# A change to a kernel

A Trainium2 kernel in raw Bass. Each change is traced through the code before it is run; then its result is given, and at the end why.

## The inputs

From the reference program:

~~~python
D_MODEL = 1024
BATCH = 1
SEQ = 256
DEPTH = 2
N_MIXERS = 2
N_MAMBA = (DEPTH + 1) // 2
N_MOBA = DEPTH // 2
SSM_EXPAND = 2
SSM_D_INNER = SSM_EXPAND * D_MODEL
SSM_HEAD_DIM = 64
SSM_HEADS = SSM_D_INNER // SSM_HEAD_DIM
SSM_GROUPS = 8
SSM_HEADS_PER_GROUP = SSM_HEADS // SSM_GROUPS
SSM_STATE = 128
SSM_CONV = 4
SSM_CHUNK = 256
SSM_CONV_DIM = SSM_D_INNER + 2 * SSM_GROUPS * SSM_STATE
SSM_IN_DIM = SSM_D_INNER + SSM_CONV_DIM + SSM_HEADS
ATTN_HEAD_DIM = 64
ATTN_HEADS = D_MODEL // ATTN_HEAD_DIM
MOBA_BLOCK = 256
MOBA_TOPK = 3
MOBA_Q_CHUNK = 16
ALIBI_MAX_BIAS = 8.0
D_FF = 2816
RMS_EPS = 1e-6
N_CONV_LAYERS = (DEPTH + N_MIXERS - 1) // N_MIXERS
N_NSA_LAYERS = DEPTH // N_MIXERS
CONV_WIDTH = 31
N_HEADS = 16
HEAD_DIM = 64
N_KV = 4
GROUP = N_HEADS // N_KV
ROT_DIM = HEAD_DIM // 4
ROPE_THETA = 500000.0
CMP_LEN = 32
CMP_STRIDE = 16
CMP_HIDDEN = 256
SEL_LEN = 64
SEL_TOPK = 16
WINDOW = 512
Q_BLOCK = 128
FFN_CONV_WIDTH = 3
EPS = 1e-6
PROJ_COLS = sum(PROJ_SIZES)
def setup_inputs(seed=0):
    out = dict(first_inputs(seed))
    for name, value in second_inputs(seed + 1).items():
        if name != "x":
            out[name + "_2"] = value
    return out
def setup_inputs(seed=0):
    import zlib
    import numpy as np
    out = dict(_drawn_inputs(seed))
    spreads = {}
    factors = {'ssm_conv_b': 6.036,
     'ssm_d': 4.882,
     'ssm_norm_w': 2.967,
     'conv_b_pw1_2': 3.838,
     'conv_ln_b_2': 4.021,
     'nsa_q_norm_2': 8.0,
     'nsa_kc_norm_2': 8.0,
     'nsa_ks_norm_2': 8.0,
     'nsa_kw_norm_2': 8.0,
     'nsa_pe_k_2': 8.0,
     'ffn_b_dw_2': 4.318}
    for name, (base, spread) in spreads.items():
        noise = np.random.default_rng([zlib.crc32(name.encode()), seed]).standard_normal(out[name].shape)
        drawn = base * np.exp(spread * noise) if base else spread * noise
        out[name] = __import__('jax').numpy.asarray(drawn.astype(out[name].dtype))
    for name, factor in factors.items():
        out[name] = (out[name] * factor).astype(out[name].dtype)
    return out
~~~

## The kernel

This version passes the check below. Parts that the changes do not touch are left out, as marked.

~~~python
from contextlib import ExitStack
import numpy as np
import concourse.bass as bass
from concourse import mybir
F32 = mybir.dt.float32
BF16 = mybir.dt.bfloat16
F32R = mybir.dt.float32r
ALU = mybir.AluOpType
ACT = mybir.ActivationFunctionType
AX_X = mybir.AxisListType.X
P = 128
L = 256
D = 1024
KD = D // P
FF = 2816
NF = FF // P
PAIRS = NF // 2
INNER = 2048
KI = INNER // P
# ... lines 20 to 23 left out
HD = 64
NB = 3
NCMP = 15
EPS = 1e-6
TRI = L + P
SLOT = 2048
RING = 6
# ... lines 31 to 40 left out
LAYERS = [("ffn0", FSLOTS), ("ssm", 24 + 8), ("ffn1", FSLOTS), ("ffn2", FSLOTS), ("moba", 12 + 4),
          ("ffn3", FSLOTS), ("conf", 8 + 4), ("cffn0", FSLOTS), ("nsa", 10 + 4 + 4), ("cffn1", FSLOTS)]
# ... lines 43 to 50 left out
for _name, _n in [("norm_g", 6 * KD), ("mod_b", 6 * 24), ("conv_w", 4 * 32), ("conv_b", 32),
# ... lines 52 to 54 left out
                  ("kw_norm", 1), ("pe_k", 16), ("pe_v", 16), ("ffn_dw", 2 * 3 * NF), ("ffn_db", 2 * NF)]:
# ... lines 56 to 66 left out
def constants():
    con = np.zeros((P, NCON), np.float32)
    def put(name, a):
        con[:a.shape[0], CON[name]:CON[name] + a.shape[1]] = a
    i = np.arange(P)
    t = np.arange(L)
    put("ident", np.eye(P))
    put("block", (i[:, None] // HD == i[None, :] // HD).astype(np.float32))
    tri = [(s0 + i[:, None] <= t[None, :]).astype(np.float32) for s0 in (0, P)]
    put("tri", np.concatenate([tri[0], tri[1][:, P:]], 1))
    sq = np.concatenate([1 - tri[0], (1 - tri[1])[:, P:]], 1) * np.float32(-1e30)
    put("mask_sq", sq)
    ok = np.concatenate([i[:, None] >= i[None, :], P + i[:, None] >= t[None, :]], 1)
    put("mask_qk", np.where(ok, 0.0, -1e30))
    dist = np.concatenate([i[None, :] - i[:, None], t[None, :] - (P + i[:, None])], 1)
    put("dist", np.where(ok, dist, -1e30))
    end = np.arange(32) * 16 + 31
    seen = np.concatenate([(end[None, :] <= q0 + i[:, None]) & (np.arange(32) < NCMP)[None, :] for q0 in (0, P)], 1)
    put("cmp_add", np.where(seen, 0.0, -1e30))
    put("cmp_one", seen.astype(np.float32))
    inv = (np.float32(500000.0) ** (-np.arange(8, dtype=np.float32) * np.float32(2.0 / 16))).astype(np.float32)
    ang = (t.astype(np.float32)[None, :] * inv[:, None]).astype(np.float32).astype(np.float64)
    cos, sin, rope = np.ones((P, L)), np.zeros((P, L)), np.zeros((P, P))
    for h in (0, HD):
        for half in (0, 8):
            cos[h + half:h + half + 8] = np.cos(ang)
            sin[h + half:h + half + 8] = np.sin(ang)
# ... lines 94 to 99 left out
    for par in (0, 1):
        put(f"pick{par}", (i[:, None] == par * HD + i[None, :] % HD).astype(np.float32))
# ... lines 102 to 104 left out
        self.eng, self.sem, self.n, self.off = eng, sem, 0, 0
    def link(self, ins, behind=0):
# ... lines 107 to 109 left out
def build(nc, x_in, c_in, vec_in, small_in, con_in, mod_in, w_in, out):
    with ExitStack() as ctx:
        def sb(name, shape, dt=F32):
            return ctx.enter_context(nc.sbuf_tensor(name, shape, dt))
        def sem(name):
            return ctx.enter_context(nc.semaphore(name))
# ... lines 116 to 124 left out
        h_at = nc.sbuf_base
# ... lines 126 to 133 left out
        ARENA = 24000
        arena_at = nc.sbuf_base
        arena = sb("arena", [P, ARENA])
        def part(at, *shape):
            n = int(np.prod(shape))
            assert at + n <= ARENA
            v = arena[:, at:at + n]
            if len(shape) == 2:
                return v.rearrange("p (a b) -> p a b", a=shape[0])
            if len(shape) == 3:
                return v.rearrange("p (a b c) -> p a b c", a=shape[0], b=shape[1])
            return v
# ... lines 146 to 156 stand in the diff
        row = rstd[:, L:2 * L]
        H_lo = nc.alloc_sbuf_tensor_at("H_lo", [P, KD, L], F32R, offset=h_at)
        SPLIT_AT = [ARENA - 2 * SLOT * i for i in (1, 2, 3)]
        w_hi = [rounded(f"w_hi{i}", a, SLOT) for i, a in enumerate(SPLIT_AT)]
        w_lo = [rounded(f"w_lo{i}", a + SLOT, SLOT) for i, a in enumerate(SPLIT_AT)]
        Xp = part(SPLIT_AT[1], KD, LS)
        Z = part(0, KI, L)
        XBC = part(KI * L, 2 * KI, L)
        Z_lo = rounded("Z_lo", 0, KI, L)
        Z_hi = rounded("Z_hi", KI * L, KI, L)
        at = 3 * KI * L
        cum_r = rounded("cum_r", at, TRI)
        sel_r = rounded("sel_r", at + TRI, SH)
        id_bf = nc.alloc_sbuf_tensor_at("id_bf", [P, P], BF16, offset=arena_at + 4 * (at + TRI + SH))
        mask_bf = nc.alloc_sbuf_tensor_at("mask_bf", [P, P], BF16, offset=arena_at + 4 * (at + TRI + 3 * SH))
        at += TRI + 5 * SH
        dtT = part(at, 2, SH)
        dta = part(at + 2 * SH, 2, 4 * SH)
        nacT = part(at + 10 * SH, 2, SH)
        soft = part(at + 12 * SH, 4, 2, SH)
        negA = part(at + 20 * SH, SH)
        at += 21 * SH
        H_hi_ssm = rounded("H_hi_ssm", at, KD, L)
        XT = part(at, 2, INNER)
        assert at + KD * L <= SPLIT_AT[1]
        dtw_hi = rounded("dtw_hi", 11200, KD, SH)
        dtw_lo = rounded("dtw_lo", 11456, KD, SH)
        WBUF = 3
        BARE = 3
        Wd = part(at + 2 * INNER, WBUF, 2, TRI)
        assert at + 2 * INNER + WBUF * 2 * TRI <= SPLIT_AT[0]
        YBUF = 4
        HALF = SLOT // 2
# ... lines 190 to 200 left out
        def pairs_of(at, n):
            return part(at, n, 2, TRI)
# ... lines 203 to 205 left out
        HR = nc.alloc_sbuf_tensor_at("HR", [P, KD * L + 2 * L], F32, offset=h_at)
# ... lines 207 to 211 left out
        O_hi = rounded("O_hi", 2048, KD, L)
        O_lo = rounded("O_lo", 6144, KD, L)
        H_hi_moba = rounded("H_hi_moba", 6144, KD, L)
        Hm_lo = rounded("Hm_lo", 3760, KD, LS)
# ... lines 216 to 228 left out
        H_hi_nsa = rounded("H_hi_nsa", 6144, KD, L)
        wgl_hi = rounded("wgl_hi", 4096, KD, 48)
        wgl_lo = rounded("wgl_lo", 4096 + KD * 48, KD, 48)
# ... lines 232 to 239 left out
        def spare(at, *shape):
            n = int(np.prod(shape))
            v = mflat[:, at:at + n]
            return v.rearrange("p (a b) -> p a b", a=shape[0]) if len(shape) == 2 else v
# ... lines 244 to 254 left out
        CV_hi = rounded("CV_hi", 0, KD, L)
        CV_lo = rounded("CV_lo", 5120 + L + 160, KD, L)
# ... lines 257 to 277 left out
        CONV_POOL, PRODS = ((1, 0), (3, 0), (5, DVE_TAPS[5])), 6
        prod = part(5120 + L, PRODS, L)
# ... lines 280 to 283 left out
        for n, (m, t0) in enumerate(CONV_POOL):
            PRODUCTS += [(n, m, tap, tap - t0) for tap in range(t0, 31)]
        used = []
        for n, (_, t0) in enumerate(CONV_POOL):
# ... lines 288 to 290 left out
        acc = ctx.enter_context(nc.psum_tensor("acc", [P, 4, 512], F32))
        gu = ctx.enter_context(nc.psum_tensor("gu", [P, 4, 512], F32))
        up, stat, misc = gu[:, 0:2, :], gu[:, 2, :], gu[:, 3, :]
        bare_at = [gu[:, 0:2, 0:LS], acc[:, 0:2, 0:LS], acc[:, 2:4, 0:LS]]
# ... lines 295 to 343 left out
        aux_v = sem("aux_v")
        aux_s = sem("aux_s")
        bc_ready = sem("bc_ready")
        cb_ready = sem("cb_ready")
        sel_ready = sem("sel_ready")
        xt_used = sem("xt_used")
        zg_ready = sem("zg_ready")
# ... lines 351 to 356 stand in the diff
        w_ready = sem("w_ready")
        y_done = sem("y_done")
        y_free = sem("y_free")
        score_ready = sem("score_ready")
        mask_done = sem("mask_done")
        max_ready = sem("max_ready")
        pexp_ready = sem("pexp_ready")
# ... lines 364 to 430 left out
        TURN = {"ffn0": 0, "ssm": 0, "ffn1": 2, "ffn2": 2, "moba": 2, "ffn3": 0, "conf": 0, "cffn0": 0, "nsa": 0, "cffn1": 2}
        TURN_AT = {AT_SLOT[name]: turn for name, turn in TURN.items()}
        FFNS = ("ffn0", "ffn1", "ffn2", "ffn3", "cffn0", "cffn1")
        SQ_AT = dict(zip(FFNS, (0, 2 * KD, 3 * KD, 5 * KD, 8 * KD, 10 * KD + 6)))
        FREE_AT = dict(zip(FFNS, (0, NF + 24, 2 * NF + 24, 3 * NF + 36, 4 * NF + 36, 5 * NF + 46)))
# ... lines 436 to 442 left out
        def buffer_of(n0, s):
            if n0 == AT_SLOT["ssm"] and s < 24:
                return s % 2
            if n0 == AT_SLOT["nsa"]:
                s = SPLIT_NSA.index(s)
            return (s + TURN_AT[n0]) % 3
# ... lines 449 to 453 left out
        def pairs_nsa():
            for j in range(KD):
                h = j // 4 * 8 + j % 4
                g = h // 4
                for b, (k, vc) in enumerate(((KS, 0), (KW, 256))):
# ... lines 459 to 497 left out
        def _(pool):
# ... lines 499 to 502 left out
            def attention(units, base, Pb, out=None):
# ... lines 504 to 508 left out
                for u in range(len(units) + 1):
                    if u < len(units):
                        b = u % PBUF
                        pool.wait_ge(norm_ready, base["u"] + u + 1)
                        for tt, (c0, c1) in enumerate(((0, P), (P, TRI))):
# ... lines 514 to 522 left out
            def ssm(n0):
# ... lines 524 to 526 left out
                pool.tensor_tensor(sel_r[:, :], ident[:, 0:SH], ident[:, SH:2 * SH], ALU.add)
# ... lines 528 to 530 left out
                for m in range(KI):
# ... lines 532 to 537 left out
                    if m:
# ... lines 539 to 541 left out
                        pool.tensor_tensor(sqz[:, 0, :], sqz[:, 0, :], square, ALU.add).then_inc(sqz_added, 1)
            def bare_add(sq0, square, done):
                for m in range(1, 1 + ADDED):
# ... lines 545 to 547 left out
                    pool.tensor_tensor(square(0), square(0), square(m), ALU.add).then_inc(bare_added, 1)
# ... lines 549 to 555 left out
            def ffn(name):
                i = FFNS.index(name)
                for m in range(1, 1 + FFN_ADDS):
# ... lines 559 to 561 left out
                    pool.tensor_tensor(sqr[:, 0, :], sqr[:, 0, :], sqr[:, square_at(m), :], ALU.add).then_inc(sq_added, 1)
# ... lines 563 to 567 left out
                if name == "ffn0":
                    folded += [s + 1 + 6 * (ROUNDS - 1) for s in LAST_FOLDS]
                if name == "ffn2":
                    folded += [s + 2 + 6 * (ROUNDS - 1) for s in FOLD_AT[0:2]]
                done = 0
                for f in range(NF):
                    if name == "ffn3" and 2 <= f < 2 + len(chunks):
# ... lines 575 to 580 stand in the diff
                        load_mods(n, n + 1)
                        done += 1
                assert done == len(folded)
            ffn("ffn0")
            bare_add(KD, lambda m: H[:, m, :], ADDED * BARE_NORMS.index("ssm"))
            ssm(AT_SLOT["ssm"])
            load_mods(2 * MSLOTS + 6 + MRING, 3 * MSLOTS + MRING)
# ... lines 588 to 594 left out
            for i, (n, m, tap, nth) in enumerate(PRODUCTS):
                if nth >= 2:
                    part_sum = pool_odd if nth % 2 else pool_even(m)
                    pool.wait_ge(prod_ready, i + 1)
                    adds.link(pool.tensor_tensor(part_sum, part_sum, prod[:, (i - 2 * n - 2) % PRODS, :], ALU.add),
                              behind=0 if tap == 30 else 1)
                    if tap == 30:
                        adds.link(pool.tensor_tensor(pool_even(m), pool_even(m), pool_odd, ALU.add))
# ... lines 603 to 608 left out
            ffn("cffn1")
        @block.tensor
        def _(pe):
            state = dict(h=0, free=0, sq=0, misc=0, split=-PLAIN_SLOTS, hid=0, rcp=0, conv=0)
# ... lines 613 to 620 left out
                    ins = mm(stat[:, L + tt * P:L + (tt + 1) * P], rtok[:, tt:tt + 1].to_broadcast([P, P]), ident,
                             start=(tt == 0), stop=True, skip_group_check=True)
                ins.then_inc(spread_ready, 1)
            def woven(dsts, w, cols, x_hi, x_lo, start, stop):
                for i in range(3):
                    for n, dst in enumerate(dsts):
                        part = (w_lo if i == 2 else w_hi)[w][:, cols[n]]
# ... lines 628 to 633 stand in the diff
                mm(dst, hi, x_lo, start=False, stop=False, skip_group_check=True)
                return mm(dst, lo, x_hi, start=False, stop=stop, skip_group_check=True)
            def ffn(name):
                f0, s0 = state["free"], state["split"]
                n0 = AT_SLOT[name]
                i = FFNS.index(name)
                width = L if name[0] == "c" else LS
                def gate_up(s, it=0):
                    f = hidden_tile(s)
                    pe.wait_ge(split_ready, s0 + s + 1 + it * 6)
                    if f >= 2:
                        pe.wait_ge(pair_free, f0 + f - 1 + it * 4)
                    for k in range(KD):
# ... lines 647 to 652 stand in the diff
                    ins.then_inc(slot_done, 1)
                def warm(n):
                    for _ in range(n):
                        mm(acc[:, 0, :], zeros[:, 0:P], zeros[:, 0:1].to_broadcast([P, 512]), start=True, stop=True,
                           skip_group_check=True)
                def first_part(s, k):
                    w = landed(s) if k == 0 else ring[:, s, :]
                    for e in range(2):
                        ins = mm(gu[:, 2 * s + e, 0:LS], w[:, k * L + e * P:k * L + (e + 1) * P], Xp[:, k, :],
# ... lines 662 to 694 left out
                def down(s, p, it=0, last=False):
                    pe.wait_ge(split_ready, s0 + s + 1 + it * 6)
                    pe.wait_ge(hid_ready, f0h + 2 * p + 2 + it * 4)
                    for m in range(KD):
                        for e in range(2):
                            h = (2 * p + e) % 4
                            ins = three(acc_t(m), buffer_of(n0, s), slice((e * KD + m) * P, (e * KD + m + 1) * P),
# ... lines 702 to 719 left out
                state["free"] += NF
                state["hid"] += NF
                state["split"] += FSLOTS
            def project_tile(n0, s0, s, k, x_hi, x_lo):
                for e in range(2):
                    ins = three(acc[:, s - s0, e * L:(e + 1) * L], buffer_of(n0, s),
                                slice(k * L + e * P, k * L + (e + 1) * P), x_hi[:, k, :], x_lo[:, k, :],
# ... lines 727 to 729 left out
            def project_parts(n0, s0, x_hi, x_lo, done=0, ahead=0):
                for s in range(s0, s0 + 4):
# ... lines 732 to 734 left out
                    for k in range(done if s < s0 + ahead else 0, KD):
# ... lines 736 to 738 left out
                        project_tile(n0, s0, s, k, x_hi, x_lo)
# ... lines 740 to 744 left out
            def ssm(n0):
                f0, s0 = state["free"], state["split"]
                def pair_of(n, it=0):
# ... lines 748 to 750 left out
                    for k in range(KD):
# ... lines 752 to 756 left out
                        for e in range(2):
                            ins = three(up[:, n % 2, e * L:(e + 1) * L], buffer_of(n0, n % 2),
                                        slice(k * L + e * P, k * L + (e + 1) * P), H_hi_ssm[:, k, :], H_lo[:, k, :],
# ... lines 760 to 763 left out
                for s in range(BARE):
                    pe.wait_ge(split_ready, s0 + s + 2)
                    bare_slot(s, buffer_of(n0, s), Hs_hi, Hm_lo, ADDED * BARE_NORMS.index("ssm"), spread_at=5)
# ... lines 767 to 770 left out
                for k in range(KD):
                    for i, (x, w) in enumerate(((H_hi_ssm, dtw_hi), (H_lo, dtw_hi), (H_hi_ssm, dtw_lo))):
# ... lines 773 to 848 left out
                for m in range(KD):
                    state["split"] += 1
                    pe.wait_ge(split_ready, state["split"])
                    for k in range(KI):
# ... lines 853 to 855 left out
                        ins = three(acc_t(m), buffer_of(n0, 24 + m), slice(k * P, (k + 1) * P), Z_hi[:, k, :],
# ... lines 857 to 866 left out
            def score(a, u, base):
                both = ((0, slice(0, HD)), (1, slice(HD, P)))
                if u >= 1:
                    pe.wait_ge(mask_done, base["u"] + u)
                for e, rows in both:
                    mm(acc[:, e, 0:P], a["q"][rows, a["tile"], 0:P], a["k"][rows, a["kt"], 0:P], start=True,
                       stop=True, skip_group_check=True)
                for e, rows in both:
# ... lines 875 to 877 left out
            def attention(units, base, Pb, started=0, weave=None):
                units = list(units)
                n = len(units)
                both = ((0, slice(0, HD)), (1, slice(HD, P)))
# ... lines 882 to 952 left out
            def moba(n0):
                s0, f0 = state["split"], state["free"]
                units = list(pairs_moba())
                for s in range(12):
# ... lines 957 to 962 left out
                    bank, hi, lo = up[:, (f0 + s) % 2, :], w_hi[b], w_lo[b]
# ... lines 964 to 992 left out
            def conformer(n0):
                s0 = state["split"]
                banks = (gu[:, 0, :], gu[:, 1, :], gu[:, 3, :], acc[:, 3, :])
# ... lines 996 to 1011 left out
                for m in range(KD):
# ... lines 1013 to 1018 left out
                    for k in range(KD):
# ... lines 1020 to 1026 left out
                        for e in range(2):
                            dst, cols = banks[m % 4][:, e * L:(e + 1) * L], slice(k * L + e * P, k * L + (e + 1) * P)
# ... lines 1029 to 1080 left out
                for j in range(4):
# ... lines 1082 to 1085 left out
                    for k in range(KD):
# ... lines 1087 to 1090 left out
                        for e in range(2):
                            dst, cols = acc[:, j, e * L:(e + 1) * L], slice(k * L + e * P, k * L + (e + 1) * P)
# ... lines 1093 to 1095 left out
                            else:
                                ins = mm(dst, w[:, cols], CV[:, k, :], start=(k == 0 and e == 0), stop=(k == KD - 1),
# ... lines 1098 to 1100 left out
            def nsa(n0):
                qk = [(0, Q), (2, Q), (4, Q), (6, Q), (0, KS), (0, KW)]
                f0, s0 = state["free"], state["split"] + 1
                def project(s, values=False):
# ... lines 1105 to 1107 left out
                    b = buffer_of(n0, s)
                    bank, hi, lo = up[:, state["free"] % 2, :], w_hi[b], w_lo[b]
                    for k in range(KD):
# ... lines 1111 to 1115 left out
                        for e in range(2):
                            for i, (w, x) in enumerate(((hi, H_hi_nsa), (hi, H_lo), (lo, H_hi_nsa))):
# ... lines 1118 to 1121 left out
                                ins = mm(bank[:, e * L:(e + 1) * L], a, b, start=(k == 0 and e == 0 and i == 0),
# ... lines 1123 to 1173 left out
                def compress(s, c):
                    pe.wait_ge(zk_ready, c + 1)
                    z, bank = (zk, zk2)[c], (acc[:, 3, :], acc[:, 1, :])[c]
# ... lines 1177 to 1179 left out
                    for k in range(16):
                        w = ring[:, i0:i1 + 1:i1 - i0, k * P:(k + 1) * P]
                        ins = mm(bank[0:60, 0:L], z[:, k, :], w, start=(k == 0), stop=(k == 15), skip_group_check=True)
                    ins.then_inc(slot_done, 2)
                def turn_compressed(s, c):
                    pe.wait_ge(hidrow_ready, c + 1)
                    bank = (acc[:, 3, :], acc[:, 1, :])[c]
                    for m in range(2):
                        at = m if (n0 + s) % RING < (n0 + s + 1) % RING else 1 - m
                        ins = pe.transpose(bank[:, L + 60 * m:L + 60 * m + 60], hid_rows[0:60, at * P:(at + 1) * P],
# ... lines 1190 to 1198 left out
                for k in range(KD):
                    for i, (x, w) in enumerate(((H_hi_nsa, wgl_hi), (H_lo, wgl_hi), (H_hi_nsa, wgl_lo))):
# ... lines 1201 to 1279 left out
            ffn("cffn1")
        @block.scalar
        def _(act):
# ... lines 1283 to 1288 left out
            def root(width, bank=stat, step=1):
# ... lines 1290 to 1292 left out
                act.activation(rtok[:, :], bank[:, 0:2 * step:step], ACT.Sqrt, scale=1.0 / width,
                               bias=eps[:, 0:1]).then_inc(root_ready, 1)
            def enter_ffn(name, scale, mod=False):
# ... lines 1296 to 1299 left out
                for m in range(0, KD, 2):
                    for j in (m, m + 1):
                        state["x"] += 1
                        act.wait_ge(x_ready, state["x"])
                        act.activation(Hs_hi[:, j, 0:L], X[:, j, :], ACT.Copy, scale=scale(j)).then_inc(raw_ready, 1)
# ... lines 1305 to 1309 left out
            def high(n0, s, it=0, done=None):
                n = n0 + s
                if done is not None:
# ... lines 1313 to 1318 left out
                act.activation(w_hi[buffer_of(n0, s)][:, :], ring[:, n % RING, :], ACT.Copy).then_inc(hi_ready, 1)
            def enter_first():
# ... lines 1321 to 1326 left out
                for ks in FIRST_GROUPS:
                    state["mod"] += 1
                    act.wait_ge(modvec_ready, state["mod"])
                    for k in ks:
                        act.activation(Xp[:, k, 0:L], X[:, k, :], ACT.Copy, scale=modsc[:, k:k + 1]).then_inc(first_ready, 1)
                    for k in ks:
                        act.activation(Hs_hi[:, k, 0:L], X[:, k, :], ACT.Copy, scale=modsc[:, k:k + 1]).then_inc(raw_ready, 1)
                    if ks[-1] == 1:
# ... lines 1335 to 1347 stand in the diff
                        act.activation(c[:, :, 0:width], gu[:, 2 * (f % 2):2 * (f % 2) + 2, 0:width],
                                       ACT.Copy).then_inc(pair_free, 1)
                    if s == 0 and n0:
                        root_row()
                    if s + 3 + 6 * (it if isinstance(it, int) else 0) < FSLOTS:
                        high(n0, s + 3, it)
                    if f is not None:
                        if conv:
# ... lines 1356 to 1373 left out
                state["free"] += NF
                state["hid"] += NF
                if conv:
                    state["dwc"] += NF
# ... lines 1378 to 1380 left out
            def ssm(n0):
                v, e, lnu, u = (soft[:, i].rearrange("p a h -> p (a h)") for i in range(4))
                f0, silu0 = state["free"], state["silu"]
                def high_half(s, half):
                    n, cols = n0 + s, slice(half * HALF, (half + 1) * HALF)
# ... lines 1386 to 1390 left out
                    act.activation(w_hi[buffer_of(n0, s)][:, cols], ring[:, n % RING, cols],
# ... lines 1392 to 1477 left out
            def raise_scores(u, base, Pb):
                act.wait_ge(max_ready, base["u"] + u + 1)
                b = u % PBUF
                for e in range(2):
                    for tt, (c0, c1) in enumerate(((0, P), (P, TRI))):
# ... lines 1483 to 1485 left out
            def attention(units, base, Pb, out=None, started=0):
# ... lines 1487 to 1491 left out
                for u in range(started, n + LAG):
# ... lines 1493 to 1500 left out
                    if u >= n and out is not None:
# ... lines 1502 to 1512 left out
            def enter_bare():
                state["mod"] += 1
                act.wait_ge(modvec_ready, state["mod"])
                for m in range(0, KD, 2):
                    for j in (m, m + 1):
                        state["x"] += 1
                        act.wait_ge(x_ready, state["x"])
                        act.activation(Hs_hi[:, j, 0:L], X[:, j, :], ACT.Copy, scale=modsc[:, j:j + 1]).then_inc(raw_ready, 1)
# ... lines 1521 to 1531 left out
            def bare_high(hi, tiles=range(KD)):
                for m in tiles:
                    state["xn"] += 1
                    act.wait_ge(xn_ready, state["xn"])
                    act.activation(hi[:, m, :], H[:, m, :], ACT.Identity, bias=modv[:, m:m + 1]).then_inc(raw_ready, 1)
# ... lines 1537 to 1569 left out
            def enter_conf():
                act.wait_ge(gains_ready, 2)
                for m in range(0, KD, 2):
                    for j in (m, m + 1):
                        state["x"] += 1
                        act.wait_ge(x_ready, state["x"])
                        act.activation(Hs_hi[:, j, 0:L], X[:, j, :], ACT.Copy, scale=cg[:, j:j + 1]).then_inc(raw_ready, 1)
# ... lines 1577 to 1721 left out
            def plain_ffn(name, i):
# ... lines 1723 to 1725 left out
                ffn(AT_SLOT[name], conv=True)
# ... lines 1727 to 1754 left out
            plain_ffn("cffn1", 1)
        @block.vector
        def _(dve):
# ... lines 1758 to 1762 left out
            def low(n0, s, it=0, nth=None):
                n, b = n0 + s, buffer_of(n0, s)
                dve.wait_ge(hi_ready, state["split"] + (s if nth is None else nth) + 1 + it * 6)
                dve.tensor_tensor(w_lo[b][:, :], ring[:, n % RING, :], w_hi[b][:, :].bitcast(F32),
                                  ALU.subtract).then_inc(split_ready, 1)
            def fold(m, i, it=0):
# ... lines 1769 to 1774 left out
                for e in range(2):
                    w = mring[:, n % MRING, e, :]
                    c = i + GATE_SLOT * e if n < GATE_SLOT else (m % 2) * 24 + 2 * i + e
                    total = modflat[:, c:c + 1] if isinstance(it, int) else modflat[:, bass.ds(it * (2 * MRING) + c, 1)]
# ... lines 1779 to 1787 left out
            def mod_vectors(mod, half, shifted=False, parts=(Hs_hi, Hs_lo)):
                state["mod"] += 1
                dve.wait_ge(mod_used, MSLOTS * (mod + 1))
                dve.tensor_tensor(modv[:, :], modraw[:, mod % 2, :], v1("mod_b", mod * 24, 24),
                                  ALU.add).then_inc(mod_reduced, 1)
                dve.wait_ge(mod_reduced, mod + 1)
                link(dve.tensor_scalar(gate[:, mod % 2, :], modv[:, 16:24], half, None, ALU.mult))
                dve.scalar_tensor_tensor(out=modsc[:, :], in0=modv[:, 8:16], scalar=1.0,
                                         in1=v1("norm_g", mod * KD, KD), op0=ALU.add,
                                         op1=ALU.mult).then_inc(modvec_ready, 1)
                if shifted:
                    shift = modv[:, 0:KD].unsqueeze(2).to_broadcast([P, KD, LS - L])
                    hi, lo = parts
                    link(dve.tensor_copy(hi[:, :, L:LS], shift))
                    link(dve.tensor_tensor(lo[:, :, L:LS], shift, hi[:, :, L:LS].bitcast(F32), ALU.subtract))
            def first_vectors(ks):
# ... lines 1804 to 1808 left out
                link(dve.tensor_tensor(*pairs, ALU.add))
                link(dve.tensor_copy(Xp[:, a:b, L:LS], modv[:, a:b].unsqueeze(2).to_broadcast([P, b - a, LS - L])))
                dve.scalar_tensor_tensor(out=modsc[:, a:b], in0=modv[:, KD + a:KD + b], scalar=1.0,
                                         in1=v1("norm_g", a, b - a), op0=ALU.add, op1=ALU.mult).then_inc(modvec_ready, 1)
            def low_x(tiles, scale, hi=Hs_hi, lo=Hs_lo):
                for m in tiles:
                    state["raw"] += 1
                    dve.wait_ge(raw_ready, state["raw"])
                    dve.scalar_tensor_tensor(out=lo[:, m, 0:L], in0=X[:, m, :], scalar=scale(m),
                                             in1=hi[:, m, 0:L].bitcast(F32), op0=ALU.mult,
# ... lines 1819 to 1827 left out
            def update(m, how):
                if isinstance(how, int):
                    ins = dve.scalar_tensor_tensor(out=X[:, m, :], in0=acc_t(m), scalar=gate[:, how, m:m + 1],
                                                   in1=X[:, m, :], op0=ALU.mult, op1=ALU.add)
                elif how == "bias":
                    dve.wait_ge(xf_ready, m + 1)
                    ins = dve.scalar_tensor_tensor(out=X[:, m, :], in0=acc_t(m), scalar=v1("b_pw2", m),
                                                   in1=X[:, m, :], op0=ALU.add, op1=ALU.add)
                else:
                    ins = dve.tensor_tensor(X[:, m, :], acc_t(m), X[:, m, :], ALU.add)
                ins.then_inc(x_ready, 1)
            def update_ffn(n0, how, then=None, enter=None, scale=None, parts=(Hs_hi, Hs_lo)):
                if n0 == 0:
                    dve.wait_ge(mod_used, 2 * MSLOTS)
                    dve.tensor_tensor(modv[:, 16:24], modraw[:, 0, 16:24], v1("mod_b", 16, 8), ALU.add).then_inc(mod_reduced, 1)
# ... lines 1843 to 1854 left out
                if enter is not None:
                    mod_vectors(enter, 1.0 if parts[1] is Hm_lo else 0.5, shifted=True, parts=parts)
                    scale = mod_scale
                if then is not None:
                    low(then, 0)
                for m in range(KD):
# ... lines 1861 to 1866 left out
                    if scale is not None:
                        if m % 2:
                            low_x((m - 1, m), scale, *parts)
                if scale is not None:
# ... lines 1871 to 1883 left out
                state["sq"] += KD
            def ffn(n0, i=None, then=None, mod=None, how=None, enter=None, scale=None, parts=(Hs_hi, Hs_lo)):
                if n0:
                    low(n0, 2)
                links = 0 if i is None else 8
                def after(s, it):
                    f = hidden_tile(s)
# ... lines 1891 to 1897 stand in the diff
                                    return v1(name, c + f)
                                return vec[:, bass.ds(it * 4 + (VEC[name] + c + f), 1)]
                            if f >= 2:
                                dve.wait_ge(hid_ready, state["hid"] + f - 1 + it * 4)
                            dve.wait_ge(scaled_ready, state["hid"] + f + 1 + it * 4)
                            w = [col("ffn_dw", (3 * i + j) * NF) for j in range(3)]
                            link(dve.tensor_scalar(o, a, w[2], col("ffn_db", i * NF), ALU.mult, ALU.add))
                            link(dve.scalar_tensor_tensor(out=o[:, 1:L], in0=a[:, 0:L - 1], scalar=w[1],
                                                          in1=o[:, 1:L], op0=ALU.mult, op1=ALU.add))
                            dve.scalar_tensor_tensor(out=o[:, 2:L], in0=a[:, 0:L - 2], scalar=w[0], in1=o[:, 2:L],
                                                     op0=ALU.mult, op1=ALU.add).then_inc(dwc_ready, 1)
                    if s + 3 + 6 * (it if isinstance(it, int) else 0) < FSLOTS:
                        low(n0, s + 3, it)
                    if f is not None:
                        dve.wait_ge(silu_ready, state["silu"] + f + 1 + it * 4)
                        if i is not None:
                            ins = dve.tensor_tensor(o, o, b, ALU.mult)
                        else:
                            ins = dve.scalar_tensor_tensor(out=o, in0=b, scalar=cp[:, f % 2, 1, L:L + 1], in1=o,
                                                           op0=ALU.add, op1=ALU.mult)
                        ins.then_inc(mul_ready, 1)
                    if mod is not None and s in FOLD_AT and not isinstance(it, int):
# ... lines 1920 to 1924 left out
                    if f is not None:
# ... lines 1926 to 1940 left out
                state["silu"] += NF
                state["free"] += NF
                state["hid"] += NF
# ... lines 1944 to 1948 left out
            def ssm(n0):
# ... lines 1950 to 1953 left out
                def step_front():
                    misc_wait()
                    link(dve.tensor_tensor(v, misc[:, L:L + 2 * SH].rearrange("p (a h) -> p a h", a=2),
                                           heads(v1("dt_bias", 0, SH)), ALU.add))
                    dve.scalar_tensor_tensor(out=e, in0=v, scalar=-1.0, in1=v, op0=ALU.mult,
                                             op1=ALU.min).then_inc(aux_v, 1)
                def low_half(s, half):
                    b, cols = buffer_of(n0, s), slice(half * HALF, (half + 1) * HALF)
# ... lines 1962 to 1965 left out
                    dve.tensor_tensor(w_lo[b][:, cols], ring[:, (n0 + s) % RING, cols], w_hi[b][:, cols].bitcast(F32),
                                      ALU.subtract).then_inc(split_ready if half else half_split, 1)
                def step_middle():
                    dve.wait_ge(aux_s, 3)
                    link(dve.tensor_scalar(u, e, 1.0, -1.0, ALU.add, ALU.add))
# ... lines 1971 to 1974 left out
                def step_back():
                    link(dve.tensor_tensor(lnu, lnu, u, ALU.mult))
                    link(dve.tensor_tensor(lnu, lnu, e, ALU.add))
                    dt4 = dt.unsqueeze(2).to_broadcast([P, 2, 4, SH])
                    negA4 = negA.unsqueeze(1).unsqueeze(1).to_broadcast([P, 2, 4, SH])
                    link(dve.scalar_tensor_tensor(out=dt, in0=v, scalar=0.0, in1=lnu, op0=ALU.max, op1=ALU.add))
# ... lines 1981 to 1990 left out
                for s in range(BARE, 24):
# ... lines 1992 to 1999 left out
                    if c < 16:
                        dve.wait_ge(lead_ready, c + 1)
                        for tap in range(1, 4):
                            for t in range(2):
                                o = XBC[:, 2 * c + t, tap:L]
                                ins = dve.scalar_tensor_tensor(out=o, in0=up[:, s % 2, t * L:(t + 1) * L - tap],
                                                               scalar=v1("conv_w", (3 - tap) * 32 + 2 * c + t), in1=o,
                                                               op0=ALU.mult, op1=ALU.add)
# ... lines 2008 to 2044 left out
                def skip(m):
# ... lines 2046 to 2048 left out
                    dve.scalar_tensor_tensor(out=Yt[:, m % YBUF, :], in0=XBC[:, m, :], scalar=v1("ssm_d", m),
                                             in1=up[:, m % 2, 0:L], op0=ALU.mult, op1=ALU.add).then_inc(y_free, 1)
# ... lines 2051 to 2103 left out
            def normalise(a, t, base):
# ... lines 2105 to 2107 left out
                if a["gate"] is not None:
# ... lines 2109 to 2112 left out
            def mask(a, u, base, Pb):
# ... lines 2114 to 2117 left out
                if a["slope"] is not None:
                    for e in range(2):
                        ins = dve.scalar_tensor_tensor(out=Pb[b][:, e, :], in0=cs("dist", 0, TRI),
                                                       scalar=a["slope"][e], in1=acc[:, e, 0:TRI], op0=ALU.mult,
                                                       op1=ALU.add)
                else:
                    ins = dve.tensor_tensor(Pb[b], acc[:, 0:2, 0:TRI],
                                            cs("mask_qk", 0, TRI).unsqueeze(1).to_broadcast([P, 2, TRI]), ALU.add)
# ... lines 2126 to 2163 left out
            def bare_norm(hi, behind=None):
# ... lines 2165 to 2169 left out
                for m in range(KD):
                    state["raw"] += 1
                    dve.wait_ge(raw_ready, state["raw"])
                    dve.scalar_tensor_tensor(out=H_lo[:, m, :], in0=H[:, m, :], scalar=modv[:, m:m + 1],
                                             in1=hi[:, m, :].bitcast(F32), op0=ALU.add, op1=ALU.subtract).then_inc(h_ready, 1)
# ... lines 2175 to 2205 left out
            def conformer(n0):
# ... lines 2207 to 2218 left out
                banks = (gu[:, 0, :], gu[:, 1, :], gu[:, 3, :], acc[:, 3, :])
# ... lines 2220 to 2227 left out
                def glu(m):
                    state["silu"] += 1
                    dve.wait_ge(silu_ready, state["silu"])
                    dve.scalar_tensor_tensor(out=UP[:, m, 30:30 + L], in0=glu_in[:, 0, :], scalar=v1("b_pw1", m),
                                             in1=glu_in[:, 1, :], op0=ALU.add, op1=ALU.mult).then_inc(glu_ready, 1)
# ... lines 2233 to 2275 left out
                for m in range(KD):
                    dve.tensor_tensor(CV[:, m, :], CV[:, m, :], gu[:, 0, 0:L], ALU.subtract).then_inc(aux_v, 1)
                for m in (4, 6):
                    dve.wait_ge(sq_ready, SQ_AT["cffn0"] - KD + m + 2)
                    dve.tensor_tensor(H[:, m, :], H[:, m, :], H[:, m + 1, :], ALU.add).then_inc(pair_added, 1)
# ... lines 2281 to 2292 left out
            def nsa(n0):
# ... lines 2294 to 2300 left out
                def turn(j):
# ... lines 2302 to 2311 left out
                    dve.tensor_tensor(to, to, rot, ALU.add).then_inc(misc_used, 1)
                def inverses(n0, n1):
                    c = sorted(HEAD_ORDER[n0:n1])
                    cols = slice(8 * c[0], 8 * c[-1] + 8)
# ... lines 2316 to 2410 left out
                for tt in range(2):
                    add = cs("cmp_add", tt * 32, tt * 32 + NCMP).unsqueeze(1).unsqueeze(1).to_broadcast([P, 2, 4, NCMP])
# ... lines 2413 to 2496 left out
def kernel(x, c, norm_g, mod_w, mod_b, ffn_w_gate, ffn_w_up, ffn_w_down, ssm_w_in, ssm_conv_w, ssm_conv_b,
# ... lines 2498 to 2504 left out
    A = np.asarray
    def cols(a):
# ... lines 2507 to 2510 left out
    def twice(a):
        return np.tile(A(a).reshape(-1), 2).reshape(P, 1)
# ... lines 2513 to 2529 left out
    at = np.cumsum([0, 1024] + [256] * 6 + [48])
    small = np.concatenate([w_in[:, :, INNER + 4096:].reshape(P, -1), nsa_in[:, :, at[7]:].reshape(P, -1),
                            ktiles(nsa_ck_w2_2[0]).reshape(P, -1), ktiles(nsa_cv_w2_2[0]).reshape(P, -1)], 1)
    def wide(w, width=L):
        return [w[:, :, j:j + width].reshape(P, -1) for j in range(0, w.shape[2], width)]
    def both(a, b):
# ... lines 2536 to 2585 left out
~~~

## The check

Each version is built for the chip and then run in the instruction-level simulator with its race detector on. The run must end, and the outputs must be finite and agree with the reference within bounds. A version can fail by a data race, a semaphore race, a deadlock, NaN or inf, wrong values, a read of memory that it has not written, or a refusal by the build. The simulator fills memory that was never written with NaN and refuses most reads of bytes that still belong to an earlier tile.

## Change 1, to the kernel above

~~~diff
--- before.py
+++ after.py
@@ -146,11 +146,17 @@
         def rounded(name, at, *shape):
             assert at + int(np.prod(shape)) <= ARENA
             return nc.alloc_sbuf_tensor_at(name, [P, *shape], F32R, offset=arena_at + 4 * at)
+        span_words = (arena_at - h_at) // 4 + ARENA
+        span = nc.alloc_sbuf_tensor_at("span", [P, span_words], F32R, offset=h_at)
+        def two_parts(hi, lo):
+            place = [(a.tensor.manual_sbuf_range[0] - h_at) // 4 + a.offset for a in (hi, lo)]
+            return bass.AP(span[:, :].tensor, place[0], [[span_words, P], [place[1] - place[0], 2], [1, hi.shape[-1]]])
         LS = L + 2
         act_buf = part(0, 2, L)
         hid_hi = rounded("hid_hi", 2 * L, 4, L)
         hid_lo = rounded("hid_lo", 6 * L + 160, 4, L)
         cp = part(10 * L + 160, 2, 2, LS)
+        cw = part(10 * L + 160, 2, 2, 2 * L)
         Hs_hi = rounded("Hs_hi", 32 * L, KD, LS)
         Hs_lo = nc.alloc_sbuf_tensor_at("Hs_lo", [P, KD, LS], F32R, offset=h_at)
         sqr = part(32 * L + KD * LS, 5, L)
@@ -351,6 +357,7 @@
         sq_added = sem("sq_added")
         row_ready = sem("row_ready")
         scaled_ready = sem("scaled_ready")
+        halves_added = sem("halves_added")
         mul_ready = sem("mul_ready")
         sqz_ready = sem("sqz_ready")
         exp_ready = sem("exp_ready")
@@ -575,6 +582,10 @@
                         diagonals(*chunks[f - 2])
                     pool.wait_ge(pair_free, FREE_AT[name] + f + 1)
                     both = cp[:, f % 2, :, 0:L]
+                    if name[0] == "c":
+                        both = cw[:, f % 2, :, 0:L]
+                        pool.tensor_tensor(both, both, cw[:, f % 2, :, L:2 * L], ALU.add).then_inc(halves_added, 1)
+                        pool.wait_ge(halves_added, NF * (name == "cffn1") + f + 1)
                     pool.tensor_tensor(both, both, row.unsqueeze(1).to_broadcast([P, 2, L]), ALU.mult).then_inc(scaled_ready, 1)
                     while done < len(folded) and slot_of(f) >= folded[done]:
                         n = FOLDS[name] + MRING + done
@@ -628,6 +639,12 @@
                         ins = mm(dst, part, x_lo if i == 1 else x_hi, start=start and i == 0, stop=stop and i == 2,
                                  skip_group_check=True)
                 return ins
+            def wide(banks, w, cols, x_hi, x_lo, start, stop):
+                for n, bank in enumerate(banks):
+                    mm(bank, w_hi[w][:, cols[n]], two_parts(x_hi, x_lo), start=start, stop=False, skip_group_check=True)
+                for n, bank in enumerate(banks):
+                    ins = mm(bank[:, 0:L], w_lo[w][:, cols[n]], x_hi, start=False, stop=stop, skip_group_check=True)
+                return ins
             def three(dst, w, cols, x_hi, x_lo, start, stop):
                 hi, lo = w_hi[w][:, cols], w_lo[w][:, cols]
                 mm(dst, hi, x_hi, start=start, stop=False, skip_group_check=True)
@@ -647,6 +664,11 @@
                         if s == 0:
                             state["h"] += 1
                             pe.wait_ge(h_ready, state["h"])
+                        if width == L:
+                            ins = wide([gu[:, 2 * (f % 2) + e, :] for e in range(2)], buffer_of(n0, s),
+                                       [slice(k * L + e * P, k * L + (e + 1) * P) for e in range(2)],
+                                       Hs_hi[:, k, 0:L], Hs_lo[:, k, 0:L], start=(k == 0), stop=(k == KD - 1))
+                            continue
                         ins = woven([gu[:, 2 * (f % 2) + e, 0:width] for e in range(2)], buffer_of(n0, s),
                                     [slice(k * L + e * P, k * L + (e + 1) * P) for e in range(2)],
                                     Hs_hi[:, k, 0:width], Hs_lo[:, k, 0:width], start=(k == 0), stop=(k == KD - 1))
@@ -1335,13 +1357,13 @@
                         root_row()
                 state["h"] += KD
             def ffn(n0, conv=False):
-                width = L if conv else LS
+                width = 2 * L if conv else LS
                 if n0:
                     high(n0, 2)
                 def after(s, it):
                     f = hidden_tile(s)
                     if f is not None:
-                        a, c = act_buf[:, f % 2, :], cp[:, f % 2, :, :]
+                        a, c = act_buf[:, f % 2, :], (cw if conv else cp)[:, f % 2, :, :]
                         act.wait_ge(slot_done, n0 + s + 1 + it * 6)
                         if f >= 2:
                             act.wait_ge(mul_ready, state["hid"] + f - 1 + it * 4)
@@ -1891,7 +1913,8 @@
                     if s == 0 and n0:
                         inverse_row()
                     if f is not None:
-                        o, a, b = act_buf[:, f % 2, :], cp[:, f % 2, 0, 0:L], cp[:, f % 2, 1, 0:L]
+                        c = cp if i is None else cw
+                        o, a, b = act_buf[:, f % 2, :], c[:, f % 2, 0, 0:L], c[:, f % 2, 1, 0:L]
                         if i is not None:
                             def col(name, c):
                                 if f < 2:
~~~

### Trace

1. The diff, hunk by hunk.
   - Hunk 1: `span`, an F32R alias from `h_at` to the arena's end; `two_parts(hi, lo)`, an access pattern over both parts; `cw = part(10 * L + 160, 2, 2, 2 * L)`.
   - Hunk 2: semaphore `halves_added`.
   - Hunk 3: for the "c" FFNs, Pool adds the two halves of `cw`, waits, then multiplies by `row`.
   - Hunk 4: `wide`, one 512-column matmul of `w_hi` per bank, then `w_lo` times `x_hi` into columns 0:L.
   - Hunk 5: `gate_up` uses `wide` when `width == L`.
   - Hunk 6: the ScalarE copy takes `width = 2 * L` into `cw`.
   - Hunk 7: VectorE reads `cw` where `i is not None`.

2. Size of `cw`. It starts at word 10*256+160 = 2720 and holds 2*2*512 = 2048 words, so it ends at 4768. The old `cp` held 2*2*258 = 1032 words and ended at 3752. New words are 3752..4767. Which other buffers sit there during the "c" FFNs? `Hm_lo` starts at 3760, and `wgl_hi` at 4096 with 8*48 = 384 words ends at 4480, `wgl_lo` at 4864. `O_hi` covers 2048..4095, `CV_hi` 0..2047, `CV_lo` 5120+256+160 = 5536..7583. `Hs_hi` starts at 32*256 = 8192. Within an FFN, `act_buf` takes 0..511, `hid_hi` 512..1535, `hid_lo` 6*256+160 = 1696..2719. None meets 2720..4767.

3. Is a neighbour live across cffn0 or cffn1? `wgl_hi` at 4096..4479 and `wgl_lo` at 4480..4863 overlap `cw`'s last words. If nsa splits them before cffn0 finishes, values would be lost. The code that writes them is in left-out lines; the FFN's inner loops print no such write, and the order of layers puts nsa after cffn0. `Hm_lo` at 3760..5823 belongs to bare norms ("ssm", and by `parts[1] is Hm_lo` perhaps moba and nsa): cffn0's `update_ffn` may enter nsa with `parts=(Hs_hi, Hm_lo)`. That would write `Hm_lo` in `update_ffn`, after the last hidden tile.

4. Does that write race? `mod_vectors` or `low_x` on VectorE would write 3760 onward, while `cw` was last read by VectorE's final multiply and Pool's multiply. The final VectorE `mul_ready` op for f=21 follows `scaled_ready`, and all reads of `cw` end with it. `update` reads `acc_t(m)`, which needs down projections fed by the hidden tiles. The order closes through `hid_ready`. For cffn0 the successor nsa has no modulation, since the second program uses the plain path, and `H_hi_nsa` sits at 6144. Nothing printed conflicts.

5. Before cffn0, conformer memory at 2720..4767: which reads could still run when ScalarE writes `cw`? `UP`, `glu_in` and others have unseen addresses. `CV_hi` ends at 2047; `CV` is unseen. The first `cw` write waits for `slot_done` of cffn0's slot 0, whose matmuls depend on `h_ready`, raised from X after the conformer's pointwise 2 matmuls finish. Since X updates depend on those products, conformer reads of its activations precede. Before cffn1 the same chain passes through nsa's output projection, whose `O_hi` at 2048..4095 is read by PE matmuls that complete before X is updated. `slot_done` on PE comes later in order, and the Trainium skill's TensorE page states that MATMULs complete in program order. This closes.

6. `two_parts` address. `Hs_hi[:, k, 0:L]` has row-relative offset k*258 in a tensor at arena word 8192. Place 0 is (arena_at-h_at)/4 + 8192 + k*258. `Hs_lo` lies at `h_at`, so place 1 is k*258. The step is a negative constant, -( (arena_at-h_at)/4 + 8192 ). Is it within 16 bits signed? `HR` needs 8*256+512 = 2560 words from `h_at`, so the gap between `h_at` and `arena_at` is at least 2560 words, perhaps more. The step magnitude is at least 10752, and 32768 is reached only if the gap exceeds 24576 words. SBUF has about 53248 usable words, ARENA takes 24000, the ring 6*2048 = 12288. The gap would then have to be most of the remaining space; lines 126-133 between `h_at` and the arena are left out, so count in the ring (12288) and X (2048) too. 8192 + 2560 + 12288 + 2048 = 25088, still under. The total before the arena is bounded by 29248 words, with constants and small inputs declared too, so an overflow is possible only if nearly everything comes after `h_at`.

7. Does the negative step satisfy the rule on partitions? Dimension 0 is `[span_words, P]`, exactly one row of `span`; later steps move inside the partition. The SBUF page of the Trainium skill takes partitions from dim 0 alone, with later dims as element steps. Elements stay inside the row: place 0+255 and place 1 ≥ 0. `a.offset` for a slice starting at partition 0 is the element offset k*258. Legal, and 4-byte aligned.

8. Does `span` itself count as unwritten or stale memory? It is an alias made by `alloc_sbuf_tensor_at`, as `H_lo`, `HR` and all `rounded` views are; the bytes are written through `Hs_hi` and `Hs_lo`. Both carry F32R, so the rounded operand dtype is kept.

9. The matmul: moving operand [128, 2, 256] = 512 elements into `gu[:, bank, :]`, 512 fp32 = 2048 bytes, exactly one bank. The output AP is 2-D against a 3-D input; element counts match at 512. Whether the builder compares shapes or only counts is not printed; `first_part` and `compress` use 3-D patterns split otherwise: `mm(bank[0:60, 0:L], z[:, k, :], w, ...)` passes `w` as `ring[:, i0:i1 + 1:i1 - i0, k * P:(k + 1) * P]`, shape [P, 2, 128], against 256 flat columns. The same mixture is accepted there.

10. Accumulation. k=0: bank n gets `start=True` over columns 0:512, clearing and setting the bits; then `w_lo*x_hi` adds into 0:256. k=1..7 add. At k=7 the matmuls with `stop=True` write only 0:L; no matmul that writes columns L:2L has it. The skill's PSUM page says `last_mm` has no effect on hardware. The simulator follows written-bits; `skip_group_check=True` covers the group check. Sum: first half = hi·hi + lo·hi, second half = hi·lo. Adding gives the old `woven` result.

11. Do banks collide? Indices are 2*(f%2)+e, so f=0 uses 0,1 and f=1 uses 2,3 (`stat`, `misc`). Columns L:2L of bank 2, `gu[:, 2, L:]`, hold `spread` output `stat[:, L + tt * P:...]`, read as `row` inputs. In a "c" FFN with width L, old gate_up wrote only columns 0:L of bank 2, so a live row in L:2L would survive; the new one overwrites it. Is it protected? In the non-"c" FFNs width LS = 258 with start=True in bank 2 already writes columns 256 and 257 at f=1, where the spread value would also lie, so `stat` must have been consumed before f=1's matmuls, or the wait lies elsewhere.

12. Follow that. The gate_up of f=1 in a "c" FFN waits `split_ready` and, only for f >= 2, `pair_free`. `root_row()` on ScalarE and `inverse_row()` on VectorE run in `after(s=0)`. Statistic matmuls on PE follow or precede slot 1 in left-out lines 662-694. The shared `gate_up` and its waits serve both widths, and the LS width clobbers columns 256-257 of bank 2, which the row would own. f=3 waits for `pair_free`, that is for ScalarE's copy of f=1's banks. The order for `stat` thus had to hold for LS already, unless the plain path differs in left-out lines.

13. Pool. `pool.wait_ge(pair_free, FREE_AT[name] + f + 1)`: ScalarE's copy done. Pool adds in place over [P,2,256], increments `halves_added`, then waits. For cffn0 f=0 needs 1, f=21 needs 22; cffn1 f=0 needs 22+1 = 23. NF = 22 matches. In-place add reads and writes identical elements. Does a loop run for "c" names on PE/ACT with a register `it`? Pool's loop is plain Python with constant counts, so the new wait is too, provided Pool's `ffn` is not inside a hardware loop. No reset appears.

14. Reuse of `cw` slot f%2: ScalarE at f=2 waits `mul_ready` ≥ hid+1, i.e. VectorE's f=0 multiply, which follows `scaled_ready`, thus Pool's reads. The sole consumer change is `c = cp if i is None else cw`, and b reads `c[:, f%2, 1, 0:L]`, both within the Pool result. With `conv`, ScalarE's silu reads `act_buf`; the bias column `L:L+1` in `cp` is used only when i is None.

15. ScalarE copy shape: `c[:, :, 0:512]` from `gu[:, 2*(f%2):+2, 0:512]`, two whole banks, all written columns. Any warm-up or `pe` path that fills only 0:L for the c layers? `first_part` uses LS and belongs to ffn0. No unwritten column is read.

16. Weighing. The riskiest new access is the 512-column write to bank 2 at f=1 beside `stat[:, L:2L]`, which the LS width already touches from column 256 on; next is the negative long step of `two_parts`. Both hold on the printed lines, and the arithmetic is preserved. The forecast is a pass, with the left-out uses of 3752..4767 and of `stat` as residual risk.

Verdict before the run: it passes the check (chance of passing: 72 in 100).

### Result

The version read memory that it had not written, or went out of bounds.

~~~text
RuntimeError: Attempt to read data for sbuf tensor span_49 (id: 24) accessed memory that's potentially conflicting with
  - Hs_hi_52 (line 148, 
~~~

## Trying a fix

The read named in the message goes through `span` (`span_49`) and meets bytes tied to `Hs_hi_52`; the message is cut after that first name. `enter_conf` shows how `Hs_hi` is filled: ScalarE writes `Hs_hi[:, j, 0:L]`, and `low_x` writes the low part through `Hs_lo`. Then `wide` reads both through `two_parts`, whose tensor is `span`. The older printed aliases are read under the name that wrote them; the line `return bass.AP(span[:, :].tensor, ...)` breaks that, although the address arithmetic is right. A repair has to write and read these bytes under one tensor while keeping the 512-column matmul. Making `Hs_hi` and `Hs_lo` views of `span` does so for every producer at once; `Hs_lo` has the same slip and is mended too. The addresses stay as they were.

~~~diff
--- before.py
+++ after.py
@@ -150,5 +150,5 @@
         span = nc.alloc_sbuf_tensor_at("span", [P, span_words], F32R, offset=h_at)
         def two_parts(hi, lo):
-            place = [(a.tensor.manual_sbuf_range[0] - h_at) // 4 + a.offset for a in (hi, lo)]
+            place = [a.offset for a in (hi, lo)]
             return bass.AP(span[:, :].tensor, place[0], [[span_words, P], [place[1] - place[0], 2], [1, hi.shape[-1]]])
         LS = L + 2
@@ -158,6 +158,7 @@
         cp = part(10 * L + 160, 2, 2, LS)
         cw = part(10 * L + 160, 2, 2, 2 * L)
-        Hs_hi = rounded("Hs_hi", 32 * L, KD, LS)
-        Hs_lo = nc.alloc_sbuf_tensor_at("Hs_lo", [P, KD, LS], F32R, offset=h_at)
+        hs_at = (arena_at - h_at) // 4 + 32 * L
+        Hs_hi = span[:, hs_at:hs_at + KD * LS].rearrange("p (k l) -> p k l", k=KD)
+        Hs_lo = span[:, 0:KD * LS].rearrange("p (k l) -> p k l", k=KD)
         sqr = part(32 * L + KD * LS, 5, L)
         row = rstd[:, L:2 * L]
~~~

Every printed producer and reader slices `Hs_hi` and `Hs_lo`, so they now all go through `span`, and `two_parts` takes both offsets from that same tensor. No buffer moves and no semaphore count changes. The new risks are a left-out line that needs a tensor rather than a view, and a check that treats the stepped operand as one range from low to high part. The wide write over `stat[:, L:2 * L]` and the larger `cw` may still hide a second fault. Chance of passing: 66 in 100.

The patched version passed the check.

The run confirms that writing and reading both parts through `span` satisfies the check; the patched version was not run on a chip. The patch only quiets the check: the instructions, their addresses and their order stay the same, the 512-column matmul included. It gives up the bound assert in `rounded` for `Hs_hi`. "The older printed aliases are read under the name that wrote them" is partly a guess: for `CV_lo` no write or read is printed. By its name `enter_conf` is the conformer's entry; `enter_ffn` prints the same write to `Hs_hi`, and the call that fills it for a "c" FFN is in left-out lines.

## Why change 1 failed

The deciding rule comes from the section on the check: it refuses most reads of bytes that still belong to an earlier tile. Before the change, `woven` took `Hs_hi[:, k, 0:width]` and `Hs_lo[:, k, 0:width]`, the tensors that the producers wrote. After it, the `w_hi` matmul of `wide` read the same bytes through `span`, which no printed line writes.

On a chip. Only the checker objects to this; by the code and the pages no harm to the result on a chip follows (not run).

The trace in hindsight. Step 8 drew a false conclusion, that `span` is safe to read, from facts that are true: "It is an alias made by `alloc_sbuf_tensor_at`, as `H_lo`, `HR` and all `rounded` views are; the bytes are written through `Hs_hi` and `Hs_lo`." It had the fact that fails and closed on resemblance: a shared way of allocating does not make the writer and the reader one tensor.

Step 2's "None meets 2720..4767" is true of `act_buf`, `hid_hi` and `hid_lo`, the three buffers named just before it. `O_hi` (2048..4095), `Hm_lo`, `wgl_hi` and `wgl_lo` do meet that range, and steps 3 to 5 take them up. Step 9 is wrong that `first_part` uses a 3-D pattern: its printed operands, such as `Xp[:, k, :]`, are 2-D, and `compress` is the one that shows the mixture.

Step 6 never closed the step size: its 25088 is one guessed magnitude, under 32768, while its own bound on the gap permits more. The patched version keeps the same step and passes. Step 16 ranks bank 2 and the step length as the riskiest places and omits the ownership of `span`. Its "Both hold on the printed lines" claims too much, since step 12 leaned on left-out lines and step 6 left the step length open.

To carry over. When a change reads existing bytes through a new overlapping SBUF tensor, check that the bytes of each read were last written under that same tensor or a view of it, because this checker tracks ownership by tensor and not by address alone.
